# A change to a kernel

A Trainium2 kernel in raw Bass. Each change is traced through the code before it is run; then its result is given, and at the end why.

## The inputs

From the reference program:

~~~python
D_MODEL = 1024
BATCH = 1
SEQ = 512
DEPTH = 1
MIX_WIDTH = D_MODEL
ATTN_WIDTH = D_MODEL // 2
HGRN_WIDTH = MIX_WIDTH - ATTN_WIDTH
DIFF_HEADS = 4
DIFF_VDIM = ATTN_WIDTH // DIFF_HEADS
DIFF_QK = DIFF_VDIM // 2
Q_BLOCK = 128
HGRN_HEADS = 4
HGRN_DIM = HGRN_WIDTH // HGRN_HEADS
HGRN_CHUNK = 64
PEER_HEADS = 8
N_KEYS = 128
N_EXPERTS = N_KEYS * N_KEYS
PEER_TOPK = 16
PEER_QDIM = 256
PEER_QHALF = PEER_QDIM // 2
PEER_TOKEN_BLOCK = 128
N_MOD = 6
EPS = 1e-6
SPLIT_SIZES = [DIFF_HEADS * 2 * DIFF_QK, DIFF_HEADS * 2 * DIFF_QK, ATTN_WIDTH,
               HGRN_WIDTH, HGRN_WIDTH, HGRN_WIDTH, HGRN_WIDTH]
IN_COLS = sum(SPLIT_SIZES)
SPLIT_POINTS = [int(v) for v in np.cumsum(SPLIT_SIZES)[:-1]]
kernel_name = "hybrid_diffattn_hgrn2_peer_block"
_drawn_inputs = setup_inputs
def setup_inputs(seed: int = 0) -> dict:
    key = jax.random.key(seed)
    ks = jax.random.split(key, 20)
    f32 = jnp.float32
    D = D_MODEL
    nrm = lambda k, shp, s: jax.random.normal(k, shp, f32) * s
    gain = lambda k, shp: 1.0 + 0.02 * jax.random.normal(k, shp, f32)
    return {
        "x": nrm(ks[0], (BATCH, SEQ, D), 1.0),
        "c": nrm(ks[1], (BATCH, D), 1.0),
        "w_ada": nrm(ks[2], (DEPTH, D, N_MOD * D), 0.5 * D ** -0.5),
        "b_ada": nrm(ks[3], (DEPTH, N_MOD * D), 0.02),
        "g_pre_mix": gain(ks[4], (DEPTH, D)),
        "g_post_mix": gain(ks[5], (DEPTH, D)),
        "g_pre_ffn": gain(ks[6], (DEPTH, D)),
        "g_post_ffn": gain(ks[7], (DEPTH, D)),
        "w_in": nrm(ks[8], (DEPTH, D, IN_COLS), D ** -0.5),
        "lam_qk": nrm(ks[9], (DEPTH, 4, DIFF_QK), 0.1),
        "g_diff_sub": gain(ks[10], (DEPTH, DIFF_VDIM)),
        "lb_theta": nrm(ks[11], (DEPTH + 1, HGRN_WIDTH), 0.1),
        "g_hgrn_out": gain(ks[12], (DEPTH, HGRN_DIM)),
        "w_out": nrm(ks[13], (DEPTH, MIX_WIDTH, D), MIX_WIDTH ** -0.5),
        "w_pq": nrm(ks[14], (DEPTH, D, PEER_HEADS * PEER_QDIM), D ** -0.5),
        "sub_keys": nrm(ks[15], (DEPTH, PEER_HEADS, 2, N_KEYS, PEER_QHALF), PEER_QHALF ** -0.5),
        "expert_u": nrm(ks[16], (DEPTH, N_EXPERTS, D), D ** -0.5),
        "expert_v": nrm(ks[17], (DEPTH, N_EXPERTS, D), D ** -0.5),
    }
def setup_inputs(seed=0):
    import zlib
    import numpy as np
    out = dict(_drawn_inputs(seed))
    spreads = {}
    factors = {'g_post_ffn': 8.0, 'lam_qk': 3.484, 'lb_theta': 4.566, 'g_hgrn_out': 3.08}
    for name, (base, spread) in spreads.items():
        noise = np.random.default_rng([zlib.crc32(name.encode()), seed]).standard_normal(out[name].shape)
        drawn = base * np.exp(spread * noise) if base else spread * noise
        out[name] = __import__('jax').numpy.asarray(drawn.astype(out[name].dtype))
    for name, factor in factors.items():
        out[name] = (out[name] * factor).astype(out[name].dtype)
    return out
~~~

## The kernel

This version passes the check below. Parts that the changes do not touch are left out, as marked.

~~~python
from contextlib import ExitStack
import concourse.bass as bass
from concourse import mybir
F32 = mybir.dt.float32
F32R = mybir.dt.float32r
BF16 = mybir.dt.bfloat16
U32 = mybir.dt.uint32
ALU = mybir.AluOpType
ACT = mybir.ActivationFunctionType
AX_X = mybir.AxisListType.X
P = 128
D = 1024
S = 512
TT = S // P
KC = D // P
HEADS = 4
HD = 128
QK = 64
W4 = HEADS * S
PH = 8
TOPK = 16
NKEY = 128
# ... lines 23 to 27 left out
RAW = 4
SPLIT = (2, 4)
UNIT = 1024
JG = 4
GROUPS = NKEY // JG
TB = 32
NTB = S // TB
class Steps:
    def __init__(self, sem):
        self.sem = sem
        self.n = 0
    def then(self, eng, ins):
        self.n += 1
        ins.then_inc(self.sem, 1)
        eng.wait_ge(self.sem, self.n)
class LoopSteps:
    def __init__(self, sem, i, each):
        self.sem, self.i, self.each = sem, i, each
        self.n = 0
    def then(self, eng, ins):
        self.n += 1
        ins.then_inc(self.sem, 1)
        eng.wait_ge(self.sem, self.i * self.each + self.n)
    def done(self):
        assert self.n == self.each, self.n
class Memory:
    pass
def build(nc, a):
    with ExitStack() as outer:
        m = Memory()
        def sb(name, shape, dt=F32, stack=outer):
            return stack.enter_context(nc.sbuf_tensor(name, shape, dt))
        def sem(name):
            return outer.enter_context(nc.semaphore(name))
        m.sb, m.sem = sb, sem
        m.psum = [outer.enter_context(nc.psum_tensor(f"bank{i}", [P, 512], F32)) for i in range(8)]
# ... lines 64 to 66 left out
        m.ident = sb("ident", [P, P])
# ... lines 68 to 71 left out
        m.mod = sb("mod", [P, 48])
        m.bada = sb("bada", [P, 48])
        m.gains = sb("gains", [P, 4, KC])
        m.cact = sb("cact", [P, KC])
        m.scale = sb("norm_scale", [P, KC])
        m.rowg = sb("rowg", [P, 2, D])
        m.ss = sb("sumsq", [P, TT])
        m.rstd = sb("rstd", [P, TT])
        m.rows = sb("rows", [P, TT, D])
        m.unit_landed = [sem(f"unit_landed{i}") for i in range(RAW)]
        m.unit_hi = sem("unit_hi")
        m.unit_lo = sem("unit_lo")
        m.unit_used = sem("unit_used")
        m.unit_evac = sem("unit_evac")
# ... lines 86 to 89 left out
        m.actT = sb("actT", [P, 2, KC, S], F32R)
# ... lines 91 to 98 left out
        m.v_raw = sb("v_raw", [P, JG, D])
        m.early_in = sb("early_in", [P, JG, S])
        m.u_landed = sem("u_landed")
# ... lines 102 to 123 stand in the diff
            act.wait_ge(m.unit_landed[u], k * 16 + (n0 // RAW + 1) * 16)
            if not (first and n0 == 0 and u < m.split):
                act.wait_ge(m.unit_used, i + (n0 - m.split + 1 + u))
            nc.scalar.activation(hl[:, 0, u % m.split, :], raw[:, u, :], ACT.Copy).then_inc(m.unit_hi, 1)
    body(0, 0, True)
    if count > RAW:
        with act.Fori(1, count // RAW) as k:
            body(k * RAW, k, False)
def unit_lo(nc, dve, m, raw, hl, u, n):
    dve.wait_ge(m.unit_hi, n + 1)
    nc.vector.tensor_tensor(hl[:, 1, u % m.split, :], raw[:, u, :], hl[:, 0, u % m.split, :].bitcast(F32),
                            ALU.subtract).then_inc(m.unit_lo, 1)
PASSES = ((0, 0), (0, 1), (1, 0))
def column_units_pe(nc, pe, m, hl, n0, e0, count, piece_lo=None):
    def body(i, first):
        for u in range(RAW):
            pe.wait_ge(m.unit_lo, i + (n0 + 1 + u))
            if not (first and e0 == 0 and u < 2):
                pe.wait_ge(m.unit_evac, i + (e0 - 1 + u))
            bank = m.psum[u % 2]
            for kc in range(KC):
                if piece_lo is not None and first and u == 0:
                    pe.wait_ge(piece_lo, kc + 1)
                for j, (a, b) in enumerate(PASSES):
                    last = nc.tensor.matmul(bank[:], hl[:, a, u % m.split, kc * P:(kc + 1) * P],
                                            m.actT[:, b, kc, :], start=(kc == 0 and j == 0),
                                            stop=(kc == KC - 1 and j == 2))
            last.then_inc(m.unit_used, 1)
# ... lines 152 to 154 left out
def column_units_dve(nc, dve, m, raw, hl, dst, n0, e0, count):
    def body(i, last):
        for u in range(RAW):
            if not (last and u == RAW - 1):
                unit_lo(nc, dve, m, raw, hl, (u + 1) % RAW, i + (n0 + u + 1))
            dve.wait_ge(m.unit_used, i + (n0 + u + 1))
            nc.vector.tensor_copy(dst[:, bass.ds(i * S + u * S, S)], m.psum[u % 2][:]).then_inc(m.unit_evac, 1)
# ... lines 162 to 164 left out
def row_units_pe(nc, pe, m, hl, n0, e0, groups, piece_lo=None):
    def body(g, parity, first):
        for u in range(RAW):
            pe.wait_ge(m.unit_lo, g * RAW + (n0 + 1 + u))
            if piece_lo is not None and first:
                pe.wait_ge(piece_lo, 2 * u + 2)
            for t in range(TT):
                if u == 0 and not first:
                    pe.wait_ge(m.unit_evac, g * TT + (e0 - TT + t + 1))
                for c in range(2):
                    kc = 2 * u + c
                    for j, (a, b) in enumerate(PASSES):
                        last = nc.tensor.matmul(m.psum[4 + t][:], m.actT[:, a, kc, t * P:(t + 1) * P],
                                                hl[:, b, u % m.split, c * S:(c + 1) * S],
                                                start=(kc == 0 and j == 0), stop=(kc == KC - 1 and j == 2))
            last.then_inc(m.unit_used, 1)
# ... lines 181 to 187 stand in the diff
        for u in range(RAW):
            if not (g == groups - 1 and u == RAW - 1) and not (g == 0 and u + 1 < done):
                unit_lo(nc, dve, m, raw, hl, (u + 1) % RAW, g * RAW + (n0 + u + 1))
# ... lines 191 to 197 stand in the diff
ADA_SLOTS = 4
ADA_FIRST = 16 // ADA
ADA_PE = (0, 6)
ADA_DVE = [c for c in range(ADA_FIRST) if c not in ADA_PE]
ADA_POOL = 32 // ADA
def ada_pe(nc, pe, m, c):
    pe.wait_ge(m.ada_landed[c % ADA_SLOTS], 16 * (c // ADA_SLOTS + 1))
    for n in range(ADA):
        col = c * ADA + n
        for kc in range(KC):
# ... lines 208 to 216 stand in the diff
        ins = nc.vector.scalar_tensor_tensor(out, w[:, :, kc], m.cact[:, kc:kc + 1], out, ALU.mult, ALU.add)
        if kc < KC - 1:
            m.dve.then(dve, ins)
    ins.then_inc(m.ada_dved, 1)
def sum_partitions(nc, m, out, rows):
    return nc.tensor.matmul(out, rows, m.ones[:, 0:1], start=True, stop=True)
def ada_pool(nc, pool, m, acc, st, slot, landed, i):
    w = m.wada[:, slot]
    pool.wait_ge(m.ada_landed[slot], landed)
    st.then(pool, nc.gpsimd.tensor_tensor(w, w, m.cact[:].unsqueeze(1).unsqueeze(3).to_broadcast([P, ADA, KC, P]),
                                          ALU.mult))
    st.then(pool, nc.gpsimd.tensor_tensor(w[:, :, 0:4], w[:, :, 0:4], w[:, :, 4:8], ALU.add))
    st.then(pool, nc.gpsimd.tensor_tensor(w[:, :, 0:2], w[:, :, 0:2], w[:, :, 2:4], ALU.add))
    nc.gpsimd.tensor_tensor(acc[:, bass.ds(i * ADA, ADA), :], w[:, :, 0], w[:, :, 1], ALU.add
                            ).then_inc(m.ada_pooled, 1)
def norm_stats(nc, act, m, x, scratch, rows_ready, out_sem):
    for t in range(TT):
        rows_ready(act, t)
        m.act.then(act, nc.scalar.activation(scratch, x[:, t, :], ACT.Square, accum_out=m.ss[:, t:t + 1]))
    nc.scalar.activation(m.rstd[:], m.ss[:], ACT.Sqrt, bias=m.eps[:, 0:1], scale=1.0 / D).then_inc(out_sem, 1)
def norm_rows_dve(nc, dve, m, x, xn, stats, stats_n, xn_ready):
    dve.wait_ge(stats, stats_n)
# ... lines 239 to 246 stand in the diff
            if dc == 0 and xn_ready is not None:
                pe.wait_ge(xn_ready, t + 1)
# ... lines 249 to 256 stand in the diff
        modulate(nc, m, piece[:, dc % 2, :], m.psum[banks + dc % 2][:], modulated, sh, dc).then_inc(bank_free, 1)
        act.wait_ge(bank_free, dc + 1)
        nc.scalar.activation(actT[:, 0, dc, :], piece[:, dc % 2, :], ACT.Copy).then_inc(hi_ready, 1)
def modulate(nc, m, out, x, modulated, sh, dc):
# ... lines 261 to 268 stand in the diff
def stage_project(nc, a, m):
    m.keep = ExitStack()
# ... lines 271 to 276 stand in the diff
    m.ada_used, m.ada_dved, m.ada_pooled = m.sem("ada_used"), m.sem("ada_dved"), m.sem("ada_pooled")
    m.kk = m.wada[:, 2].rearrange("p a k n -> p (a k n)")
    m.restart = m.wada[:, 3].rearrange("p a k n -> p (a k n)")[:, 0:W4 // 2].bitcast(BF16)
    q = m.projT[:, 2 * W4:3 * W4]
    f = m.projT[:, 3 * W4:4 * W4]
    theta = m.small[:, 4 * QK:4 * QK + 2 * HEADS]
    with ExitStack() as own:
        x = m.rows
        m.actT = m.sb("actT1", [P, 2, KC, S], F32R, own)
        xn = m.projN[:, 0:TT * D].rearrange("p (t d) -> p t d", t=TT)
        raw = m.sb("raw1", [P, RAW, UNIT], F32, own)
# ... lines 288 to 294 stand in the diff
        small = m.sem("small_landed")
        ident_ready = m.sem("ident_ready")
        const_ready = m.sem("const_ready")
        c_ready = m.sem("c_ready")
        stats = m.sem("stats1")
        xn_ready = m.sem("xn_ready1")
        transposed = m.sem("transposed1")
        bank_free = m.sem("bank_free1")
        hi_ready = m.sem("hi_ready1")
        piece_lo = m.sem("piece_lo1")
        scale_ready = m.sem("scale_ready1")
# ... lines 306 to 312 stand in the diff
            for t in range(TT):
                sp.dma_start(x[:, t, :], a.x[t * P:(t + 1) * P, :]).then_inc(x_landed[t], 16)
                if t == 0:
                    sp.dma_start(m.cact[:], a.c).then_inc(small, 16)
                    sp.dma_start(m.bada[:], a.b_ada).then_inc(small, 16)
                    sp.dma_start(m.gains[:], a.gains).then_inc(small, 16)
            for c in range(ADA_FIRST):
# ... lines 320 to 322 left out
                elif before >= 0:
                    sp.wait_ge(m.ada_dved, ADA_DVE.index(before) + 1)
                sp.dma_start(m.wada[:, c % ADA_SLOTS], a.w_ada[c]).then_inc(m.ada_landed[c % ADA_SLOTS], 16)
            sp.dma_start(m.small[:], a.small).then_inc(small_landed, 16)
            def two_chunks(k, done):
                c = ADA_FIRST + 2 * done
                if isinstance(k, int) and k + done == 0:
                    sp.wait_ge(m.ada_used, len(ADA_PE))
                    sp.wait_ge(m.ada_dved, len(ADA_DVE))
# ... lines 332 to 343 left out
        def _(pool):
# ... lines 345 to 348 left out
            nc.gpsimd.tensor_copy(m.ident_bf[:], m.ident[:]).then_inc(ident_ready, 1)
# ... lines 350 to 353 left out
            pool.wait_ge(first_summed, 1)
            st = LoopSteps(ada_step, 0, 6)
            for i in range(2):
                ada_pool(nc, pool, m, acc, st, 2 + i, 48, i)
            st.done()
            pool.wait_ge(m.ada_pooled, 2)
# ... lines 360 to 370 stand in the diff
            act.wait_ge(small, 48)
            nc.scalar.activation(m.cact[:], m.cact[:], ACT.Silu).then_inc(c_ready, 1)
            norm_stats(nc, act, m, x, scratch[:], lambda e, t: e.wait_ge(x_landed[t], 16), stats)
            for dc in range(KC):
                act.wait_ge(transposed, dc + 1)
                nc.scalar.activation(xT[:, dc, :], m.psum[dc % 2][:], ACT.Copy).then_inc(bank_free, 1)
            for u in range(2):
                act.wait_ge(m.unit_landed[u], 16)
                nc.scalar.activation(hl[:, 0, u, :], raw[:, u, :], ACT.Copy).then_inc(m.unit_hi, 1)
            act.wait_ge(bank_free, KC)
            act.wait_ge(scale_ready, 1)
            for dc in range(KC):
                if dc >= 2:
                    act.wait_ge(piece_lo, dc - 1)
                modulate(nc, m, piece[:, dc % 2, :], xT[:, dc, :], True, 0, dc).then_inc(evened, 1)
                act.wait_ge(evened, dc + 1)
                nc.scalar.activation(m.actT[:, 0, dc, :], piece[:, dc % 2, :], ACT.Copy).then_inc(hi_ready, 1)
# ... lines 388 to 391 left out
            act.wait_ge(m.unit_evac, 16)
            nc.scalar.activation(f, f, ACT.Sigmoid).then_inc(sig_ready, 1)
            nc.scalar.activation(q, q, ACT.Silu).then_inc(sig_ready, 1)
            units_hi(nc, act, m, raw, hl, 16 + RAW, RAW)
            act.wait_ge(gate_ready, 1)
            nc.scalar.activation(f, f, ACT.Ln).then_inc(log_ready, 1)
            units_hi(nc, act, m, raw, hl, 16 + 2 * RAW, RAW)
        @block.vector
        def _(dve):
# ... lines 401 to 407 stand in the diff
            nc.vector.scalar_tensor_tensor(m.scale[:], m.mod[:, 8:16], 1.0, m.gains[:, 0, :],
                                           ALU.add, ALU.mult).then_inc(scale_ready, 1)
            split_dve(nc, dve, m.actT, piece, hi_ready, piece_lo)
            column_units_dve(nc, dve, m, raw, hl, m.projT, 0, 0, 16)
# ... lines 412 to 414 left out
            def gates_of_recurrence(g):
                V = nc.vector
                if g == 0:
                    dve.wait_ge(sig_ready, 2)
                    m.dve.then(dve, V.tensor_scalar(m.lb[:, 1, :], m.lb[:, 0, :], -1.0, 1.0, ALU.mult, ALU.add))
                    for h in range(HEADS):
                        fh = f[:, h * S:(h + 1) * S]
                        last = V.tensor_scalar(fh, fh, m.lb[:, 1, h:h + 1], m.lb[:, 0, h:h + 1], ALU.mult, ALU.add)
                    m.dve.then(dve, last)
                    dve.wait_ge(m.ada_pooled, 2)
                    V.tensor_scalar(m.kk, f, -1.0, 1.0, ALU.mult, ALU.add).then_inc(gate_ready, 1)
                elif g == 1:
                    dve.wait_ge(log_ready, 1)
# ... lines 428 to 435 stand in the diff
            pe.wait_ge(c_ready, 1)
            ada_pe(nc, pe, m, 0)
            transpose_pe(nc, pe, m, xn, 0, xn_ready, bank_free, transposed)
            def sums_of_dve(some):
                for i in some:
                    pe.wait_ge(m.ada_dved, i + 1)
                    for n in range(ADA):
                        col = ADA_DVE[i] * ADA + n
                        last = sum_partitions(nc, m, m.psum[7][:, col:col + 1], acc[:, i * ADA + n, :])
# ... lines 445 to 447 left out
            ada_pe(nc, pe, m, 6)
            sums_of_dve(range(3, len(ADA_DVE))).then_inc(first_summed, 1)
# ... lines 450 to 459 stand in the diff
OWN_REF = 3
CHUNK = P
NCH = S // CHUNK
STEPS_A = HEADS * TT
LEVEL_AT = 8
LEVEL_END = LEVEL_AT + HEADS * len(LEVELS) // 2
# ... lines 466 to 468 left out
def stage_mix(nc, a, m):
    with ExitStack() as own:
        def sb(name, shape, dt=F32):
            return m.sb(name, shape, dt, own)
        cat = m.rows
        q = m.projT[:, 2 * W4:3 * W4]
        f = m.projT[:, 3 * W4:4 * W4]
        av = m.projN[:, 0:TT * S].rearrange("p (t n) -> p t n", t=TT)
        hi = m.projN[:, TT * S:2 * TT * S].rearrange("p (t n) -> p t n", t=TT)
# ... lines 478 to 484 stand in the diff
        state = sb("state", [P, NCH - 1, HEADS * HD])
        prob = sb("prob", [P, 2, S])
# ... lines 487 to 494 left out
        Z = sb("Z", [P, 2, 2])
        rz = sb("rz", [P, 2, 2])
        ss = sb("ss2", [P, 2, TT, HEADS])
        small = m.small
        lam = small[:, 0:4 * QK]
# ... lines 500 to 505 stand in the diff
        scores = m.sem("scores")
        bias_ready = m.sem("bias_ready")
# ... lines 508 to 524 left out
        squares = m.sem("squares")
# ... lines 526 to 581 left out
        def _(act):
            A = nc.scalar.activation
# ... lines 584 to 586 left out
            for n in range(STEPS_A + 1):
                if n < STEPS_A:
# ... lines 589 to 592 left out
                    for j in range(2):
                        A(prob[:, j, 0:k], m.psum[2 * (n % 2) + j][:, 0:k], ACT.Exp, bias=nbias[:, n % 2, j:j + 1],
                          scale=QK ** -0.5, accum_out=Z[:, n % 2, j:j + 1]).then_inc(probs_ready, 1)
# ... lines 596 to 631 left out
        def _(dve):
# ... lines 633 to 650 left out
            for n in range(STEPS_A + 2):
# ... lines 652 to 672 left out
                if item is not None:
# ... lines 674 to 683 left out
                    else:
# ... lines 685 to 687 left out
                        e = E[:, SLOT_E[item], :].rearrange("p (n c) -> p n c", c=2 * h)
                        ref = bv[:, :, h - 1:h].to_broadcast([P, W4 // (2 * h), 2 * h])
                        V.tensor_tensor(e, bv, ref, ALU.subtract).then_inc(diff_ready, 1)
                if n >= 2:
                    o = n - 2
# ... lines 693 to 698 stand in the diff
                    level_copies(n)
            for n in range(NCH - 1):
                dve.wait_ge(kv_done, n + 1)
# ... lines 702 to 705 left out
                else:
# ... lines 707 to 710 left out
                    V.tensor_tensor(st, st, kv, ALU.add).then_inc(state_ready, 1)
            def inverse_norms(half):
                dve.wait_ge(roots, half + 1)
                V.reciprocal(ss[:, half], ss[:, half]).then_inc(inverses, 1)
                dve.wait_ge(inverses, half + 1)
            def sum_squares(half, t):
                dve.wait_ge(squares, half * TT + t + 1)
# ... lines 718 to 736 left out
        def _(pe):
# ... lines 738 to 740 left out
            def level_matmuls(n):
                for u in range(2 * (n - LEVEL_AT), 2 * (n - LEVEL_AT) + 2):
# ... lines 743 to 746 left out
                    for c in range(NCH):
                        at = slice(h * S + c * CHUNK, h * S + (c + 1) * CHUNK)
# ... lines 749 to 751 left out
            for n in range(STEPS_A + 2):
                if n < STEPS_A:
# ... lines 754 to 757 left out
                    for j in range(2):
                        part = slice(j * QK, (j + 1) * QK)
                        bank = m.psum[2 * (n % 2) + j]
# ... lines 761 to 764 left out
                if n >= 2:
# ... lines 766 to 768 left out
                    if o >= 1:
                        pe.wait_ge(attn_read, o)
                    for kb in range(t + 1):
# ... lines 772 to 778 stand in the diff
                    pe.wait_ge(mixed_ready, o + 1)
                    if o >= 1:
                        pe.wait_ge(mixedT_ready, o)
                    for kb in range(o % TT + 1):
                        last = T.transpose(m.psum[4][:, kb * P:(kb + 1) * P], mixed[:, o % 2, kb * P:(kb + 1) * P],
                                           m.ident[:])
# ... lines 785 to 803 left out
            for t in range(NCH):
                if t >= 1:
                    pe.wait_ge(state_ready, t)
                for h in range(HEADS):
                    at = slice(h * S + t * CHUNK, h * S + (t + 1) * CHUNK)
# ... lines 809 to 815 left out
def stage_join(nc, a, m):
    h2T = m.actT
    with ExitStack() as own:
        m.actT = m.sb("catT", [P, 2, KC, S], F32R, own)
        catT = m.actT
        raw, hl = m.raw, m.hl
        x = m.sb("x3", [P, TT, D], F32, own)
        piece = m.sb("piece3", [P, 2, S], F32, own)
        scratch = m.sb("scratch3", [P, D], F32, own)
        gcol = m.sb("gcol", [P, 2, KC], F32, own)
        diag = m.sb("diag", [P, 2 * KC, P], F32, own)
        y = m.rows[:].rearrange("p t d -> p (t d)").rearrange("p (g t n) -> p t g n", g=2, t=TT)
        sem = m.sem
        x_landed = sem("x_again_landed")
        diag_ready, row_ready = sem("diag_ready"), sem("row_ready")
        cat_tr, cat_free, cat_lo, cat_hi = sem("cat_tr"), sem("cat_free"), sem("cat_lo"), sem("cat_hi")
        stats = sem("stats3")
        x2_ready, x2_stored = sem("x2_ready"), sem("x2_stored")
        stats_b, xn_ready = sem("stats3b"), sem("xn_ready3")
        transposed, bank_free, hi_ready, piece_lo = sem("tr3"), sem("free3"), sem("hi3"), sem("lo3")
# ... lines 836 to 851 stand in the diff
            sp.wait_ge(x2_ready, TT)
            sp.dma_start(a.x2, x[:]).then_inc(x2_stored, 16)
            sp.wait_ge(x2_stored, 16)
        @block.gpsimd
        def _(pool):
            for u in range(RAW):
                pool.wait_ge(m.unit_hi, n0 + 8 + u + 1)
                nc.gpsimd.tensor_tensor(hl[:, 1, u, :], raw[:, u, :], hl[:, 0, u, :].bitcast(F32), ALU.subtract
                                        ).then_inc(m.unit_lo, 1)
        @block.scalar
        def _(act):
            A = nc.scalar.activation
            def hi(n, landed):
                u = n % RAW
# ... lines 866 to 884 stand in the diff
                act.wait_ge(m.unit_used, n0 + n - RAW + 1)
                hi(n, (rounds + n // RAW + 1) * 16)
            norm_stats(nc, act, m, x, scratch[:], lambda e, t: e.wait_ge(x2_ready, t + 1), stats_b)
            split_act(nc, act, m, h2T, 4, piece, transposed, bank_free, piece_lo, hi_ready, True, 24)
# ... lines 889 to 927 stand in the diff
    m.evacs += 8
    m.actT = h2T
# ... lines 930 to 934 left out
def candidate_sums(eng, out, first, second):
    at = 0
    for a0, a1, n in ROWS:
        c = a1 - a0
        o = out[:, :, at:at + c * n].rearrange("p h (a b) -> p h a b", a=c)
        last = eng.tensor_tensor(o, first[:, :, a0:a1].unsqueeze(3).to_broadcast([P, TT, c, n]),
# ... lines 941 to 943 left out
def stage_select(nc, a, m):
    with ExitStack() as own:
        def sb(name, shape, dt=F32):
            return m.sb(name, shape, dt, own)
        qT = sb("qT", [P, RAW, S])
        keys = sb("keys", [P, HJ * NKEY])
        raw, hl = m.raw, m.hl
# ... lines 951 to 971 left out
        sem = m.sem
        keys_landed = sem("keys_landed")
# ... lines 974 to 980 left out
        n0, e0 = m.units, m.evacs
# ... lines 982 to 984 left out
        def _(sp):
            sp.dma_start(keys[:], a.keys).then_inc(keys_landed, 16)
            units_load(nc, sp, m, a.w_pq, raw, n0, HJ, done=RAW)
            def body(i, first):
                for u in range(RAW):
                    sp.wait_ge(m.unit_lo, i + (n0 + HJ - RAW + 1 + u))
                    sp.dma_start(raw[:, u, :], a.u[bass.ds(i + u, 1), :, :].rearrange("a p f -> p (a f)")
                                 ).then_inc(m.unit_landed[u], 16)
                    if not (first and u < 2):
                        sp.wait_ge(m.unit_evac, i + (e0 + HJ + u - 1))
                        sp.dma_start(a.early[bass.ds(i + (u - 2), 1), :, :].rearrange("a p f -> p (a f)"),
                                     early[:, u % 2, :]).then_inc(early_stored[u % 2], 16)
# ... lines 997 to 1032 left out
        def _(act):
            def hi(i, k, u):
                act.wait_ge(m.unit_landed[u], k * 16 + (n0 // RAW + 1) * 16)
                act.wait_ge(m.unit_used, i + (n0 - m.split + 1 + u))
                nc.scalar.activation(hl[:, 0, u % m.split, :], raw[:, u, :], ACT.Copy).then_inc(m.unit_hi, 1)
# ... lines 1038 to 1145 left out
        def _(pe):
            def unit(i, u, first):
                pe.wait_ge(m.unit_lo, i + (n0 + 1 + u))
                if not (first and u < 2):
                    pe.wait_ge(m.unit_evac, i + (e0 - 1 + u))
                bank = m.psum[u % 2]
                for kc in range(KC):
                    for j, (x, z) in enumerate(PASSES):
                        last = nc.tensor.matmul(bank[:], hl[:, x, u % m.split, kc * P:(kc + 1) * P],
                                                m.actT[:, z, kc, :], start=(kc == 0 and j == 0),
# ... lines 1156 to 1161 stand in the diff
                for t in range(TT):
                    last = nc.tensor.matmul(m.psum[2 + u % RAW][:, t * P:(t + 1) * P],
                                            qT[:, u % RAW, t * P:(t + 1) * P],
                                            keys[:, bass.ds((i + u) * NKEY, NKEY)], start=True, stop=True)
                last.then_inc(scored, 1)
            def queries_round(i, first):
                for u in range(RAW):
# ... lines 1169 to 1175 stand in the diff
            unit(HJ, 0, False)
            score(HJ, -1, False)
            for u in range(1, RAW):
                unit(HJ, u, False)
            with pe.Fori(HJ // RAW + 1, ROUNDS) as k:
# ... lines 1181 to 1189 left out
ROUND = 8
ACT_ROWS = 2
PER = 4
CHUNKS = ROUND // PER
BUFS = 4
DROW = NKEY * S + 1024
def stage_gates(nc, a, m):
    with ExitStack() as own:
        def sb(name, shape, dt=F32):
            return m.sb(name, shape, dt, own)
# ... lines 1200 to 1208 left out
        sem = m.sem
# ... lines 1210 to 1215 left out
        rounds = 2 * TB // ROUND
# ... lines 1217 to 1219 left out
        def _(pool):
# ... lines 1221 to 1224 left out
            def body(i, first):
                for b in range(rounds):
                    pool.wait_ge(hits_ready, i * rounds + (b + 1))
                    if not (first and b < BUFS):
                        pool.wait_ge(gated, i * (rounds * CHUNKS) + (b + 1 - BUFS) * CHUNKS)
                    n = bass.ds(i * (rounds * ROUND) + b * ROUND, pool_n)
                    nc.gpsimd.tensor_tensor(
                        onehot1[:, b % BUFS, 0:pool_n, :].rearrange("p t k -> p k t"), hits[:, b % BUFS, :, 0:pool_n],
                        slotsT[:, 2, n].unsqueeze(1).to_broadcast([P, NKEY, pool_n]), ALU.mult
                        ).then_inc(pool_rows, 1)
# ... lines 1235 to 1238 left out
        def _(act):
            def scale_rows(i, b, first):
# ... lines 1241 to 1243 left out
                for u in range(pool_n, ROUND):
                    last = nc.scalar.activation(onehot1[:, b % BUFS, u, :], hits[:, b % BUFS, :, u], ACT.Copy,
                                                scale=gate[:, b % BUFS, u:u + 1])
                last.then_inc(act_rows, 1)
            def read_gates(i, b, first):
# ... lines 1249 to 1251 left out
                for c in range(CHUNKS):
                    act.wait_ge(gated, i * (rounds * CHUNKS) + (b * CHUNKS + c + 1))
                    at = (b * ROUND + c * PER) % TB
# ... lines 1255 to 1257 left out
            def body(i, first):
                for b in range(rounds):
                    scale_rows(i, b, first)
                    if b >= 1:
                        read_gates(i, b - 1, first)
                    elif not first:
                        read_gates(i - 1, rounds - 1, False)
# ... lines 1265 to 1269 left out
        def _(sp):
# ... lines 1271 to 1275 left out
            with sp.Fori(0, pairs) as p:
                for k in range(2):
                    sp.wait_ge(gates_read, p * (2 * TB // PER) + ((k + 1) * (TB // PER)))
                    dst = a.gates[:, 0:NKEY * S].rearrange("p (g n) -> p g n", n=NTB * JG * TB)
# ... lines 1280 to 1284 left out
        def _(dve):
# ... lines 1286 to 1288 left out
            def body(i, first):
                for b in range(rounds):
                    if not (first and b < BUFS):
                        dve.wait_ge(gated, i * (rounds * CHUNKS) + (b + 1 - BUFS) * CHUNKS)
                    n = bass.ds(i * (rounds * ROUND) + b * ROUND, ROUND)
                    V.tensor_copy(gate[:, b % BUFS, :], slotsT[:, 2, n])
                    V.tensor_tensor(hits[:, b % BUFS], iota_bf[:],
                                    first_bf[:, n].unsqueeze(1).to_broadcast([P, NKEY, ROUND]), ALU.is_equal
                                    ).then_inc(hits_ready, 1)
                    V.tensor_tensor(onehot2[:, b % BUFS], iota[:].unsqueeze(1).to_broadcast([P, ROUND, NKEY]),
                                    slotsT[:, 1, n].unsqueeze(2).to_broadcast([P, ROUND, NKEY]), ALU.is_equal
                                    ).then_inc(second_ready, 1)
# ... lines 1301 to 1304 left out
        def _(pe):
            def body(i, first):
                for b in range(rounds):
                    pe.wait_ge(pool_rows, i * rounds + (b + 1))
                    pe.wait_ge(second_ready, i * rounds + (b + 1))
                    for c in range(CHUNKS):
                        if not (first and b < BUFS):
                            pe.wait_ge(gates_read, i * (rounds * CHUNKS) + ((b - BUFS) * CHUNKS + c + 1))
                        if c == pool_n // PER:
                            pe.wait_ge(act_rows, i * rounds + (b + 1))
                        for k in range(PER):
                            u = c * PER + k
                            last = nc.tensor.matmul(m.psum[CHUNKS * (b % BUFS) + c][:, k * NKEY:(k + 1) * NKEY],
                                                    onehot1[:, b % BUFS, u, :], onehot2[:, b % BUFS, u, :],
                                                    start=True, stop=True)
                        last.then_inc(gated, 1)
# ... lines 1321 to 1323 left out
def stage_experts(nc, a, m):
    with ExitStack() as own:
        def sb(name, shape, dt=F32):
            return m.sb(name, shape, dt, own)
# ... lines 1328 to 1335 left out
        sem = m.sem
# ... lines 1337 to 1343 left out
        squares, stats, out_ready = sem("squares5"), sem("stats5"), sem("out_ready")
# ... lines 1345 to 1391 left out
        def _(act):
# ... lines 1393 to 1424 left out
            for t in range(TT):
                m.act.then(act, nc.scalar.activation(v_raw[:, t, :], y[:, t, :], ACT.Square,
                                                     accum_out=m.ss[:, t:t + 1]))
            nc.scalar.activation(m.rstd[:], m.ss[:], ACT.Sqrt, bias=m.eps[:, 0:1], scale=1.0 / D).then_inc(stats, 1)
        @block.vector
        def _(dve):
# ... lines 1431 to 1455 left out
            def add(g):
# ... lines 1457 to 1483 left out
        def _(pe):
# ... lines 1485 to 1501 left out
            with pe.Fori(PRE, GROUPS) as g:
# ... lines 1503 to 1512 left out
                def piece(p, j):
# ... lines 1514 to 1531 left out
def kernel(**inputs):
# ... lines 1533 to 1540 left out
    def rows(w):
# ... lines 1542 to 1546 left out
    parts = [w_in[:, i * S:(i + 1) * S] for i in range(7)]
# ... lines 1548 to 1573 left out
    a.gates = nc.dram_tensor("expert_gates", (P, DROW), F32).ap()
# ... lines 1575 to 1578 left out
~~~

## The check

Each version is built for the chip and then run in the instruction-level simulator with its race detector on. The run must end, and the outputs must be finite and agree with the reference within bounds. A version can fail by a data race, a semaphore race, a deadlock, NaN or inf, wrong values, a read of memory that it has not written, or a refusal by the build. The simulator fills memory that was never written with NaN and refuses most reads of bytes that still belong to an earlier tile.

## Change 1, to the kernel above

~~~diff
--- before.py
+++ after.py
@@ -102,22 +102,22 @@
         m.early_landed = [sem(f"early_landed{j}") for j in range(JG)]
         stage_gates(nc, a, m)
         stage_experts(nc, a, m)
-def units_load(nc, sp, m, src, raw, n0, count, between=None, done=0):
-    def body(i, k, first):
+def units_load(nc, sp, m, src, raw, n0, count, after=None, done=0):
+    def body(i, first):
         for u in range(RAW):
-            if between and u == 2 and not (first and n0 == 0):
-                between(k)
             if first and u < done:
                 continue
             if not (first and n0 == 0):
                 sp.wait_ge(m.unit_lo, i + (n0 - RAW + 1 + u))
             sp.dma_start(raw[:, u, :], src[bass.ds(i + u, 1), :, :].rearrange("a p f -> p (a f)")
                          ).then_inc(m.unit_landed[u], 16)
-    body(0, 0, True)
-    if between and n0 == 0:
-        between(0)
+    body(0, True)
+    if after:
+        after(0)
     with sp.Fori(1, count // RAW) as k:
-        body(k * RAW, k, False)
+        body(k * RAW, False)
+        if after:
+            after(k)
 def units_hi(nc, act, m, raw, hl, n0, count, done=0):
     def body(i, k, first):
         for u in range(done if first else 0, RAW):
@@ -181,7 +181,7 @@
     body(0, 0, True)
     with pe.Fori(1, groups) as g:
         body(g, 0, False)
-def row_units_dve(nc, dve, m, raw, hl, dst, n0, e0, groups, after=None, done=0):
+def row_units_dve(nc, dve, m, raw, hl, dst, n0, e0, groups, after=None, done=0, evac=None):
     if not done:
         unit_lo(nc, dve, m, raw, hl, 0, n0)
     for g in range(groups):
@@ -191,7 +191,10 @@
         dve.wait_ge(m.unit_used, g * RAW + (n0 + RAW))
         for t in range(TT):
             at = g * TT * S + t * S
-            nc.vector.tensor_copy(dst[:, at:at + S], m.psum[4 + t][:]).then_inc(m.unit_evac, 1)
+            if evac:
+                evac(g, t, m.psum[4 + t][:]).then_inc(m.unit_evac, 1)
+            else:
+                nc.vector.tensor_copy(dst[:, at:at + S], m.psum[4 + t][:]).then_inc(m.unit_evac, 1)
         if after:
             after(g)
 ADA = 2
@@ -208,9 +211,9 @@
             last = nc.tensor.matmul(m.psum[7][:, col:col + 1], m.wada[:, c % ADA_SLOTS, n, kc, :],
                                     m.cact[:, kc:kc + 1], start=(kc == 0), stop=(kc == KC - 1))
     last.then_inc(m.ada_used, 1)
-def ada_dve(nc, dve, m, acc, c, i):
-    w = m.wada[:, c % ADA_SLOTS]
-    dve.wait_ge(m.ada_landed[c % ADA_SLOTS], 16 * (c // ADA_SLOTS + 1))
+def ada_dve(nc, dve, m, acc, slot, landed, i):
+    w = m.wada[:, slot]
+    dve.wait_ge(m.ada_landed[slot], landed)
     out = acc[:, i * ADA:(i + 1) * ADA, :]
     m.dve.then(dve, nc.vector.tensor_scalar(out, w[:, :, 0], m.cact[:, 0:1], None, ALU.mult))
     for kc in range(1, KC):
@@ -239,8 +242,10 @@
     m.dve.then(dve, nc.vector.reciprocal(m.rstd[:], m.rstd[:]))
     for t in range(TT):
         nc.vector.tensor_scalar(xn[:, t, :], x[:, t, :], m.rstd[:, t:t + 1], None, ALU.mult).then_inc(xn_ready, 1)
-def transpose_pe(nc, pe, m, xn, banks, xn_ready, bank_free, transposed):
+def transpose_pe(nc, pe, m, xn, banks, xn_ready, bank_free, transposed, between=None):
     for dc in range(KC):
+        if between and 2 <= dc < 6:
+            between(dc - 2)
         if dc >= 2:
             pe.wait_ge(bank_free, dc - 1)
         for t in range(TT):
@@ -249,8 +254,10 @@
             last = nc.tensor.transpose(m.psum[banks + dc % 2][:, t * P:(t + 1) * P],
                                        xn[:, t, dc * P:(dc + 1) * P], m.ident[:])
         last.then_inc(transposed, 1)
-def split_act(nc, act, m, actT, banks, piece, transposed, bank_free, piece_lo, hi_ready, modulated, sh):
+def split_act(nc, act, m, actT, banks, piece, transposed, bank_free, piece_lo, hi_ready, modulated, sh, between=None):
     for dc in range(KC):
+        if between and dc == 2:
+            between()
         act.wait_ge(transposed, dc + 1)
         if dc >= 2:
             act.wait_ge(piece_lo, dc - 1)
@@ -261,8 +268,10 @@
     if not modulated:
         return nc.scalar.activation(out, x, ACT.Copy)
     return nc.scalar.activation(out, x, ACT.Identity, scale=m.scale[:, dc:dc + 1], bias=m.mod[:, sh + dc:sh + dc + 1])
-def split_dve(nc, dve, actT, piece, hi_ready, piece_lo):
+def split_dve(nc, dve, actT, piece, hi_ready, piece_lo, between=None):
     for dc in range(KC):
+        if between and dc == 2:
+            between()
         dve.wait_ge(hi_ready, dc + 1)
         nc.vector.tensor_tensor(actT[:, 1, dc, :], piece[:, dc % 2, :], actT[:, 0, dc, :].bitcast(F32),
                                 ALU.subtract).then_inc(piece_lo, 1)
@@ -271,6 +280,7 @@
     m.projT = m.sb("projT", [P, 4 * W4], F32, m.keep)
     m.projN = m.sb("projN", [P, 3 * TT * S], F32, m.keep)
     m.wada = m.sb("wada", [P, ADA_SLOTS, ADA, KC, P], F32, m.keep)
+    m.acc = m.sb("ada_sums", [P, 32, P], F32, m.keep)
     m.small = m.sb("small2", [P, 2 * 2 * QK + 2 * HEADS + 2 * HD], F32, m.keep)
     m.lb = m.sb("lb", [P, 2, HEADS], F32, m.keep)
     m.ada_landed = [m.sem(f"ada_landed{i}") for i in range(ADA_SLOTS)]
@@ -288,7 +298,7 @@
         hl = m.sb("hl1", [P, 2, SPLIT[0], UNIT], F32R, own)
         m.split = SPLIT[0]
         piece = m.sb("piece1", [P, 2, S], F32, own)
-        acc = m.sb("ada_sums", [P, 32, P], F32, own)
+        acc = m.acc
         scratch = acc[:, 32 - KC:].rearrange("p a n -> p (a n)")
         xT = m.projT[:, 0:KC * S].rearrange("p (k s) -> p k s", k=KC)
         x_landed = [m.sem(f"x_tile{t}_landed") for t in range(TT)]
@@ -306,7 +316,7 @@
         evened = m.sem("transposed_read1")
         small_landed, theta_diff, sig_ready = m.sem("small_landed2"), m.sem("theta_diff"), m.sem("sig_ready")
         gate_ready, log_ready, restart_ready = m.sem("gate_ready"), m.sem("log_ready"), m.sem("restart_ready")
-        ada_step, ada_summed, first_summed = m.sem("ada_step"), m.sem("ada_summed"), m.sem("first_summed")
+        ada_step, first_summed = m.sem("ada_step"), m.sem("first_summed")
         block = own.enter_context(nc.Block())
         @block.sync
         def _(sp):
@@ -360,11 +370,13 @@
             m.pool.then(pool, nc.gpsimd.memset(m.restart, 1.0))
             nc.gpsimd.memset(m.restart.rearrange("p (n c) -> p n c", c=CHUNK)[:, :, 0:1], 0.0
                              ).then_inc(restart_ready, 1)
-            with pool.Fori(1, ADA_POOL // 2) as k:
+            last = ADA_POOL // 2 - 1
+            with pool.Fori(1, last) as k:
                 st = LoopSteps(ada_step, k, 6)
                 for i in range(2):
                     ada_pool(nc, pool, m, acc, st, i, k * 16 + 32, k * 2 + i)
                 st.done()
+            ada_pool(nc, pool, m, acc, LoopSteps(ada_step, last, 6), 0, last * 16 + 32, last * 2)
         @block.scalar
         def _(act):
             act.wait_ge(const_ready, 3)
@@ -401,7 +413,7 @@
             norm_rows_dve(nc, dve, m, x, xn, stats, 1, xn_ready)
             dve.wait_ge(c_ready, 1)
             for i, c in enumerate(ADA_DVE):
-                ada_dve(nc, dve, m, acc, c, i)
+                ada_dve(nc, dve, m, acc, c % ADA_SLOTS, 16 * (c // ADA_SLOTS + 1), i)
             unit_lo(nc, dve, m, raw, hl, 0, 0)
             dve.wait_ge(first_summed, 1)
             m.dve.then(dve, nc.vector.tensor_tensor(m.mod[:, 0:16], m.psum[7][:, 0:16], m.bada[:, 0:16], ALU.add))
@@ -428,8 +440,8 @@
                     dve.wait_ge(restart_ready, 1)
                     m.dve.then(dve, V.tensor_tensor_scan(f, m.restart, f, 0.0, ALU.mult, ALU.add))
             row_units_dve(nc, dve, m, raw, hl, m.projN, 16, 16, 3, gates_of_recurrence)
-            dve.wait_ge(ada_summed, 1)
-            nc.vector.tensor_tensor(m.mod[:, 16:48], m.psum[3][:, 0:32], m.bada[:, 16:48], ALU.add)
+            ada_dve(nc, dve, m, acc, 1, (ADA_POOL // 2 + 1) * 16, ADA_POOL - 1)
+            dve.wait_ge(m.ada_dved, len(ADA_DVE) + 1)
         @block.tensor
         def _(pe):
             pe.wait_ge(ident_ready, 1)
@@ -450,10 +462,6 @@
             pe.wait_ge(bank_free, KC)
             column_units_pe(nc, pe, m, hl, 0, 0, 16, piece_lo)
             row_units_pe(nc, pe, m, hl, 16, 16, 3)
-            pe.wait_ge(m.ada_pooled, ADA_POOL)
-            for n in range(32):
-                last = sum_partitions(nc, m, m.psum[3][:, n:n + 1], acc[:, n, :])
-            last.then_inc(ada_summed, 1)
     m.units, m.evacs = 28, 28
 LEVELS = ("own", 8, 16, 32, 64)
 OWN = 8
@@ -478,7 +486,7 @@
         hg = m.projN[:, 2 * TT * S:3 * TT * S]
         kk = m.kk
         b = f
-        E = sb("E", [P, 2, W4])
+        E = m.wada[:, 0:2].rearrange("p s a k n -> p s (a k n)")
         F = sb("F", [P, 4, W4])
         attnT = sb("attnT", [P, HEADS, S])
         kbT = sb("kbT", [P, NCH - 1, HEADS * HD])
@@ -500,6 +508,7 @@
         g_diff = small[:, 4 * QK + 2 * HEADS:4 * QK + 2 * HEADS + HD]
         g_hgrn = small[:, 4 * QK + 2 * HEADS + HD:]
         masks_ready = m.sem("masks_ready")
+        mod_summed, mod_read = m.sem("mod_summed"), m.sem("mod_read")
         hg_ready = m.sem("hg_ready")
         lam_sums = m.sem("lam_sums")
         lam_exps = m.sem("lam_exps")
@@ -693,6 +702,10 @@
                     h, t = divmod(o, TT)
                     dve.wait_ge(attn_out, o + 1)
                     V.tensor_copy(cat[:, t, h * HD:(h + 1) * HD], m.psum[5][:, 0:HD]).then_inc(attn_read, 1)
+                if n == LEVEL_AT - 1:
+                    dve.wait_ge(mod_summed, LEVEL_AT)
+                    V.tensor_tensor(m.mod[:, 16:48], m.psum[7][:, 0:32], m.bada[:, 16:48], ALU.add
+                                    ).then_inc(mod_read, 1)
                 if n == LEVEL_AT:
                     dve.wait_ge(masks_ready, 2)
                 if LEVEL_AT <= n < LEVEL_END:
@@ -772,7 +785,13 @@
                         last = T.matmul(m.psum[5][:, 0:HD], mixedT[:, o % 2, kb * P:(kb + 1) * P],
                                         av[:, kb, h * HD:(h + 1) * HD], start=(kb == 0), stop=(kb == t))
                     last.then_inc(attn_out, 1)
+                if n < LEVEL_AT:
+                    for c in range(n * 32 // LEVEL_AT, (n + 1) * 32 // LEVEL_AT):
+                        last = sum_partitions(nc, m, m.psum[7][:, c:c + 1], m.acc[:, c, :])
+                    last.then_inc(mod_summed, 1)
                 if LEVEL_AT <= n < LEVEL_END:
+                    if n == LEVEL_AT:
+                        pe.wait_ge(mod_read, 1)
                     level_matmuls(n)
                 if 1 <= n <= STEPS_A:
                     o = n - 1
@@ -836,16 +855,13 @@
         squared, parts_added = sem("squared3"), sem("parts_added")
         parts = m.sb("sumsq_parts", [P, 2, TT], F32, own)
         n0, e0 = m.units, m.evacs
-        def diagonals(g):
-            if g == 0:
-                for c in range(2 * KC):
-                    nc.vector.tensor_scalar(diag[:, c, :], m.ident[:], gcol[:, c // KC, c % KC:c % KC + 1], None,
-                                            ALU.mult).then_inc(diag_ready, 1)
         block = own.enter_context(nc.Block())
         @block.sync
         def _(sp):
-            sp.dma_start(x[:], a.x.rearrange("(t p) d -> p t d", p=P)).then_inc(x_landed, 16)
-            units_load(nc, sp, m, a.w_out, raw, n0, 8)
+            def residual(k):
+                if isinstance(k, int):
+                    sp.dma_start(x[:], a.x.rearrange("(t p) d -> p t d", p=P)).then_inc(x_landed, 16)
+            units_load(nc, sp, m, a.w_out, raw, n0, 8, residual)
             for u in range(RAW):
                 sp.wait_ge(m.unit_lo, n0 + 8 - RAW + 1 + u)
                 sp.dma_start(raw[:, u, :], a.w_pq[u]).then_inc(m.unit_landed[u], 16)
@@ -866,19 +882,23 @@
                 act.wait_ge(m.unit_landed[u], landed)
                 A(hl[:, 0, u, :], raw[:, u, :], ACT.Copy).then_inc(m.unit_hi, 1)
             rounds = n0 // RAW
-            for n in range(2):
-                hi(n, (rounds + 1) * 16)
-            split_act(nc, act, m, catT, 4, piece, cat_tr, cat_free, cat_lo, cat_hi, False, 0)
+            def first_hi():
+                for n in range(2):
+                    hi(n, (rounds + 1) * 16)
+            split_act(nc, act, m, catT, 4, piece, cat_tr, cat_free, cat_lo, cat_hi, False, 0, first_hi)
+            def squares(g):
+                act.wait_ge(m.unit_used, n0 + (g + 1) * RAW)
+                for t in range(TT):
+                    A(scratch[:, (t % 2) * S:(t % 2 + 1) * S], m.psum[4 + t][:], ACT.Square,
+                      accum_out=parts[:, g, t:t + 1]).then_inc(squared, 1)
+                    act.wait_ge(squared, g * TT + t + 1)
             for n in range(2, 8):
+                if n == 7:
+                    squares(0)
                 if n >= RAW:
                     act.wait_ge(m.unit_used, n0 + n - RAW + 1)
                 hi(n, (rounds + n // RAW + 1) * 16)
-            for g in range(2):
-                for t in range(TT):
-                    act.wait_ge(m.unit_evac, e0 + g * TT + t + 1)
-                    A(scratch[:, (t % 2) * S:(t % 2 + 1) * S], y[:, t, g], ACT.Square, accum_out=parts[:, g, t:t + 1]
-                      ).then_inc(squared, 1)
-                    act.wait_ge(squared, g * TT + t + 1)
+            squares(1)
             act.wait_ge(parts_added, 1)
             A(m.rstd[:], m.ss[:], ACT.Sqrt, bias=m.eps[:, 0:1], scale=1.0 / D).then_inc(stats, 1)
             for n in range(8, 8 + RAW):
@@ -889,39 +909,44 @@
         @block.vector
         def _(dve):
             V = nc.vector
-            for u in range(2):
-                unit_lo(nc, dve, m, raw, hl, u, n0 + u)
-            split_dve(nc, dve, catT, piece, cat_hi, cat_lo)
             for w, (gate, gain) in enumerate(((16, 1), (40, 3))):
                 m.dve.then(dve, V.tensor_tensor(gcol[:, w, :], m.mod[:, gate:gate + KC], m.gains[:, gain, :],
                                                 ALU.mult))
-            m.dve.then(dve, V.scalar_tensor_tensor(m.scale[:], m.mod[:, 32:40], 1.0, m.gains[:, 2, :],
-                                                   ALU.add, ALU.mult))
-            row_units_dve(nc, dve, m, raw, hl, m.rows[:].rearrange("p t d -> p (t d)"), n0, e0, 2, diagonals, 2)
-            dve.wait_ge(squared, 2 * TT)
-            V.tensor_tensor(m.ss[:], parts[:, 0], parts[:, 1], ALU.add).then_inc(parts_added, 1)
+            for c in range(2 * KC):
+                V.tensor_scalar(diag[:, c, :], m.ident[:], gcol[:, c // KC, c % KC:c % KC + 1], None, ALU.mult
+                                ).then_inc(diag_ready, 1)
+            def first_lo():
+                for u in range(2):
+                    unit_lo(nc, dve, m, raw, hl, u, n0 + u)
+            split_dve(nc, dve, catT, piece, cat_hi, cat_lo, first_lo)
             for c in range(4):
                 dve.wait_ge(row_ready, c + 1)
                 m.dve.then(dve, V.tensor_copy(m.rowg[:, c // 2, (c % 2) * S:(c % 2 + 1) * S], m.psum[c][:]))
+            m.dve.then(dve, V.scalar_tensor_tensor(m.scale[:], m.mod[:, 32:40], 1.0, m.gains[:, 2, :],
+                                                   ALU.add, ALU.mult))
+            def times_gain(g, t, bank):
+                dve.wait_ge(squared, g * TT + t + 1)
+                return V.tensor_tensor(y[:, t, g], bank, m.rowg[:, 0, g * S:(g + 1) * S], ALU.mult)
+            row_units_dve(nc, dve, m, raw, hl, None, n0, e0, 2, None, 2, times_gain)
+            V.tensor_tensor(m.ss[:], parts[:, 0], parts[:, 1], ALU.add).then_inc(parts_added, 1)
             dve.wait_ge(stats, 1)
             dve.wait_ge(x_landed, 16)
             m.dve.then(dve, V.reciprocal(m.rstd[:], m.rstd[:]))
+            dve.wait_ge(m.unit_evac, e0 + 2 * TT)
             for t in range(TT):
-                g = m.rowg[:, 0, :].rearrange("p (g n) -> p g n", g=2)
                 xt = x[:, t, :].rearrange("p (g n) -> p g n", g=2)
-                m.dve.then(dve, V.scalar_tensor_tensor(y[:, t], y[:, t], m.rstd[:, t:t + 1], g, ALU.mult, ALU.mult))
-                V.tensor_tensor(xt, xt, y[:, t], ALU.add).then_inc(x2_ready, 1)
+                V.scalar_tensor_tensor(xt, y[:, t], m.rstd[:, t:t + 1], xt, ALU.mult, ALU.add).then_inc(x2_ready, 1)
             norm_rows_dve(nc, dve, m, x, m.rows, stats_b, 1, xn_ready)
             split_dve(nc, dve, h2T, piece, hi_ready, piece_lo)
         @block.tensor
         def _(pe):
-            transpose_pe(nc, pe, m, m.rows, 4, None, cat_free, cat_tr)
-            pe.wait_ge(cat_free, KC)
-            row_units_pe(nc, pe, m, hl, n0, e0, 2, cat_lo)
-            for c in range(4):
+            def gain_row(c):
                 pe.wait_ge(diag_ready, 4 * c + 4)
                 nc.tensor.matmul(m.psum[c][:], m.ones[:], diag[:, 4 * c:4 * c + 4, :].rearrange("p c n -> p (c n)"),
                                  start=True, stop=True).then_inc(row_ready, 1)
+            transpose_pe(nc, pe, m, m.rows, 4, None, cat_free, cat_tr, gain_row)
+            pe.wait_ge(cat_free, KC)
+            row_units_pe(nc, pe, m, hl, n0, e0, 2, cat_lo)
             pe.wait_ge(m.unit_evac, e0 + 2 * TT)
             transpose_pe(nc, pe, m, m.rows, 4, xn_ready, bank_free, transposed)
     m.units += 8
@@ -1156,6 +1181,8 @@
                                                 stop=(kc == KC - 1 and j == 2))
                 last.then_inc(m.unit_used, 1)
             def score(i, u, first):
+                if first:
+                    pe.wait_ge(keys_landed, 16)
                 pe.wait_ge(m.unit_evac, i + (e0 + 1 + u))
                 if not first:
                     pe.wait_ge(scores_read, i + (u + 1 - RAW))
@@ -1169,7 +1196,6 @@
                     unit(i, u, first)
                     if not (first and u < 1):
                         score(i, u - 1, first)
-            pe.wait_ge(keys_landed, 16)
             queries_round(0, True)
             with pe.Fori(1, HJ // RAW) as k:
                 queries_round(k * RAW, False)
~~~

### Trace

**1. Hunks, in diff order.**
- `units_load`: `between` (at `u == 2`) becomes `after`, called after each round.
- `row_units_dve`: optional `evac` for banks 4..7.
- `ada_dve`: takes slot and landed count.
- `transpose_pe`, `split_act`, `split_dve`: `between` hooks.
- Project: `acc` moves to `m.keep` as `m.acc`; `ada_summed` goes; pool loses its last chunk to DVE; PE's 32 sums and the `m.mod[:, 16:48]` write leave.
- Mix: `E` aliases wada slots 0 and 1; sums go to bank 7 in n = 0..7; sems `mod_summed`, `mod_read`.
- Join: residual load later; diagonals, gain rows and `m.scale` reordered; squares read PSUM; the gain is applied at evacuation.
- Select: the `keys_landed` wait moves into `score`.

**2. Number of `after` calls.** Old column load (count 16, n0 = 0): `between(0)`, then k = 1..3, which is four. New: `after(0)`, then k = 1..3, four. Rows (12 units): three both ways. Join: `after(0)` has an int k and issues x once, so `x_landed` reaches 16; in the Fori, k is not an int and nothing is issued. The project call lines are left out, so how they pass the callback is not visible.

**3. Can the later call block SP?** `two_chunks(0, 0)` waits for `ada_used` 2 and `ada_dved` 6, fed by chunks loaded before any unit. Pool frees slots after `first_summed`, which needs no unit beyond those already issued. No printed cycle.

**4. Pool chunks.** `ADA_POOL` = 16, `last` = 7. Chunks 0, 1 use slots 2, 3 at 48. The Fori k = 1..6 covers i = 2..13 with landed k*16+32, at most 128. The tail takes slot 0, landed 144, i = 14, rows 28:30. Its `LoopSteps` base is 42: 6 from the first pair plus 36 from six trips, so the waits are 43..45. Exact.

**5. DVE chunk.** Slot 1, landed (8+1)*16 = 144, i = 15, rows 30:32. The old k = 7 waited for 144 on slot 1 too. The DVE operations are chained by `m.dve.then`, and `ada_dved` goes from 6 to 7, matching `len(ADA_DVE) + 1`. Rows 24..31 were norm scratch, written before `stats`, which DVE waited on in `norm_rows_dve`. Earlier `ada_dved` waits ask for at most 6.

**6. Who orders pool's row 28:30 write before PE's mix read?** The removed `pe.wait_ge(m.ada_pooled, ADA_POOL)` ordered it. The new reader is in another `nc.Block`. Join's `transpose_pe(..., m.rows, 4, None, ...)` reads `cat`, written by engines of the mix block, with `xn_ready` None and no wait printed before it, so the kernel's structure makes a block boundary order completions. The Trainium skill does not describe `Block`'s exit; the code supports the ordering, though a slight doubt remains.

**7. `E` alias and space.** One slot is 2*8*128 = 2048 = W4, so `[P, 2, W4]` fits. `kk` is slot 2 and `restart` slot 3: disjoint. The last users of slots 0 and 1 are in the project block. `acc` adds 16384 bytes to mix and `E` removes 2*2048*4 = 16384. Net zero; project only moves `acc`.

**8. Mix sums.** n = 0 writes columns 0..3, n = 3 writes 12..15, n = 7 writes 28..31. Each is a single start/stop matmul, so clearing bank bits harms no partial sum. Row c is mod column 16 + c. `mod_summed` reaches 8 at n = 7; DVE at n = 7 waits for 8 directly after `attn_out` 6, which PE signalled just before its sums. PE at n = 8 waits for `mod_read`, given by DVE in n = 7, before any `level_matmuls`. No cycle, and DVE's read of bank 7 is closed by that wait. The printed loop uses banks 0..3, 4 and 5; any early use of bank 7 (lambda sums, for instance) is in left-out lines.

**9. Join start.** DVE makes `gcol` (waited), then 16 diagonals. PE at dc = 2..5 waits for `diag_ready` 4, 8, 12, 16 and writes banks 0..3, while transposes use 4 and 5. DVE depends on nothing from PE there. At dc = 2 ACT does hi of units 0, 1, whose loads need `unit_lo` 25 and 26, already 28. DVE's `first_lo` waits for `unit_hi` 29 and 30, issued before ACT needs `cat_lo` 1. Closed.

**10. Does squares(0) before n = 7 deadlock?** DVE in g = 0 does lows of units 2, 3, 4; the last needs `unit_hi` 33, from hi(4) after `unit_used` 29. hi(5) and hi(6) need loads behind `unit_lo` 30 and 31, both reached. ACT then waits for `unit_used` 32, squares banks 4..7, and DVE evacuates each after `squared` t+1. In g = 1 DVE's low of unit 7 needs hi(7), which follows squares(0) and a load behind `unit_lo` 32. PE's g = 1 waits for `unit_evac` 29 + t. `squares(1)` waits for 36. All satisfied.

**11. PSUM pairs there.** ACT reads bank 4+t, then DVE reads it after `squared`, then PE overwrites it after `unit_evac`. ACT moves to another bank while DVE reads. Scratch and `parts` are ordered by the `squared` wait. `times_gain` takes one PSUM input and one SBUF input with fp32 out: legal.

**12. Values and rows.** `rowg` copies are waited on before use. `parts` hold squares before the gain, so rstd is unchanged; y*g*rstd + x equals the old sum. `y[:, t, g]` is at (g*4+t)*512, as the old `dst` was. `wait_ge(m.unit_evac, e0 + 2 * TT)` orders DVE's evacuation writes of y before y is read. `m.ss` is added after `squared` 8. `cat` is fully transposed before `unit_used` 32, hence before y overwrites it. `m.scale` is waited on by DVE and reaches ACT through `xn_ready` and `transposed`. `norm_rows_dve` overwrites rows after `stats_b`, which needs `x2_ready` 4.

**13. Select.** The first scoring, `score(0, 0, True)`, waits for `keys_landed` 16 before its matmul; the DMA is SP's first instruction. Later rounds follow on PE. `units_load` with `done=RAW` skips the whole first round, as before.

**14. Weighing.** No printed line gives a fault. The riskiest new access is PE's read of `m.acc` in mix without an `ada_pooled` wait, resting on the block boundary; next is bank 7, closed on its later side by `pe.wait_ge(mod_read, 1)`. Left-out bank use and call keywords keep some doubt. The forecast is a pass.

Verdict before the run: it passes the check (chance of passing: 83 in 100).

### Result

The version failed with a data race.

~~~text
RaceCondition: Single-core race (core 0)
WRITE(x3) without proper synchronization with prior op WRITE(x3) that updates x_again_landed to 16, but this WRITE only waited on x_again_landed >= 0. Both are SDMA packets (numbered per (queue, engine) ring, over the whole run, in the order their producers registered them): prior is packets on HWDGE queue of SP (qSPDynamicHW) engines 0,1,2,3,4,5,6,7,8,9,10,11,12,13,14,15 (#64 on engine 0); current is packets on HWDGE queue of SP (qSPDynamicHW) engines 0,1,2,3,4,5,6,7,8,9,10,11,12,13,14,15 (#69 on engine 0): same ring (engine 0), but no packet from #64 up to (not including) #69 carries DMB or  [cut]
Prior Instruction I-2429 :  SP DMACopy out=[dt.float32@x3_set:[[4096, 128], [1024, 4], [1, 1024]]] in=[dt.float32@in_x_set:[[1024, 128], [131072, 4], [1, 1024]]] queue=qSPDynamicHW mode=Copy oob_is_err=True cce_op=AluOpType.bypass single_packet=False ant_dge_precooked=True  update:S[x_again_landed]+=16
Current Instruction I-2443 :  SP DMACopy out=[dt.float32@x3_set:[[4096, 128], [1024, 4], [1, 1024]]] in=[dt.float32@in_x_set:[[1024, 128], [131072, 4], [1, 1024]]] queue=qSPDynamicHW mode=Copy oob_is_err=True cce_op=AluOpType.bypass single_packet=False ant_dge_precooked=True  update:S[x_again_landed]+=16
~~~

## Trying a fix

The message sets two SP copies, I-2429 and I-2443, against each other: both write all of x3 from in_x_set, and both add 16 to x_again_landed. The current one, I-2443, waited only for x_again_landed >= 0; the text on the barriers between #64 and #69 is cut. Only `residual` writes x there, so it issued twice. `units_load` calls `after(0)`, then `after(k)` in `sp.Fori(1, count // RAW)`. With count 8 and RAW 4 that is Fori(1, 2), one trip, so k is likely the plain int 1, and step 2's claim fails. The fault is `if isinstance(k, int):`. The repair must issue the load at k = 0 only; a wait between the copies would keep a needless second load. `two_chunks` already tests `k + done == 0`.

~~~diff
--- before.py
+++ after.py
@@ -860,5 +860,5 @@
         def _(sp):
             def residual(k):
-                if isinstance(k, int):
+                if isinstance(k, int) and k == 0:
                     sp.dma_start(x[:], a.x.rearrange("(t p) d -> p t d", p=P)).then_inc(x_landed, 16)
             units_load(nc, sp, m, a.w_out, raw, n0, 8, residual)
~~~

One residual load remains, after the first four unit loads, so x3 has a single writing DMA and `x_landed` ends at exactly 16, which DVE awaits before it adds into x. The type test still guards the comparison if k is a loop value. No count, space or semaphore target changes. What remains is a second fault behind the first, in the reordered join or in select; steps 10 to 13 found none there, so a pass is likely. Chance of passing: 87 in 100.

The patched version passed the check.

The run confirms the guard as a cure: `residual` now issues one load, and `x_landed` ends at 16. The code of `Fori` is not printed; that k was a plain int in its one trip follows from the two copies in the message, since the type test would otherwise have issued only one. The patched version was not run on a chip. Nothing of the change is given up; the load still follows the first four unit loads. "Only `residual` writes x there" holds for DMAs alone, since DVE also updates `xt` in place. "No count, space or semaphore target changes" holds for the targets and the space; the total of `x_landed` falls from 32 to 16. The change's other hunks passed together, none tested alone.

## Why change 1 failed

The Trainium skill's page on DMA decides: even on one queue, a later DMA may finish its write before an earlier one, so the queue is no substitute for a wait for the earlier one's completion. SP's waits between them were on `m.unit_lo`. On a chip the hazard is real though improbable: increments of both can fill DVE's count, and the second, late, can restore the residual over the updated `xt`. Before the change one unconditional `sp.dma_start(x[:], ...)` stood ahead of `units_load`.

The trace in hindsight. Step 2 went wrong at "in the Fori, k is not an int and nothing is issued". It assumed the type of k and never worked out the trip count for the join's 8 units. The printed code held a hint: the older callback tests the value as well as the type, while `residual` tested the type alone.

Step 12 inherits the error. It takes the x buffer as settled without a word on `x_landed`, whose total had become 32, so that a wait for 16 no longer meant that every DMA write to `x` had landed. Step 14 is wrong as well at "No printed line gives a fault": `if isinstance(k, int):` is printed.

The arithmetic in steps 4, 5, 8, 9 and 10 stands. The doubts in steps 6 and 8, over `m.acc` across the block boundary and over bank 7, concern lines that the patched version leaves unchanged, and the check raised neither.

To carry over. When a callback inside a `Fori` tells the first call from the loop's by `isinstance(k, int)`, compute the trip count: with one trip k can be a plain integer, so the value must be tested too. Then compare the semaphore's total with what the consumer waits for.
